# A change to a kernel

A Trainium2 kernel in raw Bass. Each change is traced through the code before it is run; then its result is given, and at the end why.

## The inputs

From the reference program:

~~~python
D_MODEL = 2048
BATCH = 1
SEQ = 1024
DEPTH = 1
D_MIX = D_MODEL
D_HGRN = D_MIX // 2
D_GLA = D_MIX - D_HGRN
HGRN_DK = 128
HGRN_HEADS = D_HGRN // HGRN_DK
HGRN_DV = D_HGRN // HGRN_HEADS
GLA_HEADS = 4
GLA_DK_TOTAL = D_GLA // 2
GLA_DK = GLA_DK_TOTAL // GLA_HEADS
GLA_DV = D_GLA // GLA_HEADS
GLA_GATE_RANK = 16
GLA_GATE_TAU = 16.0
PLE_DIM = 256
CHUNK = 64
EPS = 1e-6
IN_SPLITS = [D_HGRN, D_HGRN, D_HGRN, D_HGRN,
             GLA_DK_TOTAL, GLA_DK_TOTAL, D_GLA, D_GLA,
             GLA_GATE_RANK]
D_IN = sum(IN_SPLITS)
kernel_name = "hgrn2_gla_parallel_heads_ple"
_drawn_inputs = setup_inputs
def setup_inputs(seed: int = 0) -> dict:
    key = jax.random.key(seed)
    ks = jax.random.split(key, 16)
    f32 = jnp.float32
    nrm = lambda k, shape, s: (jax.random.normal(k, shape, f32) * s)
    gain = lambda k, shape: 1.0 + 0.02 * jax.random.normal(k, shape, f32)
    return {
        "x": jax.random.normal(ks[0], (BATCH, SEQ, D_MODEL), f32),
        "p": jax.random.normal(ks[1], (DEPTH, BATCH, SEQ, PLE_DIM), f32),
        "norm_mix_w": gain(ks[2], (DEPTH, D_MODEL)),
        "w_in": nrm(ks[3], (DEPTH, D_MODEL, D_IN), D_MODEL ** -0.5),
        "hgrn_lb": nrm(ks[4], (DEPTH + 1, D_HGRN), 0.1),
        "gla_gate_w2": nrm(ks[5], (DEPTH, GLA_GATE_RANK, GLA_DK_TOTAL), GLA_GATE_RANK ** -0.5),
        "gla_gate_b": nrm(ks[6], (DEPTH, GLA_DK_TOTAL), 0.01),
        "hgrn_norm_w": gain(ks[7], (DEPTH, D_HGRN)),
        "gla_norm_w": gain(ks[8], (DEPTH, D_GLA)),
        "w_out": nrm(ks[9], (DEPTH, D_MIX, D_MODEL), D_MIX ** -0.5),
        "ple_proj": nrm(ks[10], (DEPTH, PLE_DIM, D_MODEL), PLE_DIM ** -0.5),
        "ple_norm_w": gain(ks[11], (DEPTH, D_MODEL)),
        "ple_gate_norm_w": gain(ks[12], (DEPTH, D_MODEL)),
        "ple_gate_w": nrm(ks[13], (DEPTH, D_MODEL, D_MODEL), D_MODEL ** -0.5),
        "ple_gate_b": nrm(ks[14], (DEPTH, D_MODEL), 0.01),
        "final_norm_w": gain(ks[15], (D_MODEL,)),
    }
def setup_inputs(seed=0):
    import zlib
    import numpy as np
    out = dict(_drawn_inputs(seed))
    spreads = {}
    factors = {'norm_mix_w': 3.28,
     'hgrn_lb': 8.0,
     'gla_gate_b': 30.002,
     'hgrn_norm_w': 86.989,
     'gla_norm_w': 91.462,
     'ple_norm_w': 200.0,
     'ple_gate_norm_w': 64.0,
     'ple_gate_b': 200.0,
     'final_norm_w': 20.712}
    for name, (base, spread) in spreads.items():
        noise = np.random.default_rng([zlib.crc32(name.encode()), seed]).standard_normal(out[name].shape)
        drawn = base * np.exp(spread * noise) if base else spread * noise
        out[name] = __import__('jax').numpy.asarray(drawn.astype(out[name].dtype))
    for name, factor in factors.items():
        out[name] = (out[name] * factor).astype(out[name].dtype)
    return out
~~~

## The kernel

This version passes the check below. Parts that the changes do not touch are left out, as marked.

~~~python
from contextlib import ExitStack
import numpy as np
import concourse.bass as bass
from concourse import mybir
F32 = mybir.dt.float32
F32R = mybir.dt.float32r
U8 = mybir.dt.uint8
ALU = mybir.AluOpType
ACT = mybir.ActivationFunctionType
AX = mybir.AxisListType
P = 128
SEQ, D = 1024, 2048
KT = D // P
HALVES = 2
TH = SEQ // HALVES
C = 128
NC_ = TH // C
LEVELS = 7
NH, NG = 8, 4
HEADS = NH + NG
PLE = 256
# ... lines 22 to 27 left out
SLABS_H, SLABS_G = 4, 6
I_SLABS = NH * SLABS_H + NG * SLABS_G
E_SLABS, E_TILES = 2, KT
O_SLAB = I_SLABS + E_SLABS
G_SLAB = O_SLAB + KT
SLABS = G_SLAB + KT
E_TILE = I_SLABS
O_TILE = E_TILE + E_TILES
# ... lines 36 to 38 left out
SIGS = 3 * HEADS + KT
# ... lines 40 to 53 left out
class Steps:
# ... lines 55 to 65 left out
    def fresh(self):
        self.space()
        if self.n:
            self.eng.wait_ge(self.sem, self.n)
            self.eng.sem_clear(self.sem)
            self.n = 0
def build(nc, x, p, slabs, w_glr, w2, vec, lb_rows, masks, restart, ident_d, out, e_scratch):
    with ExitStack() as ctx:
# ... lines 74 to 77 left out
        act_hi = sb("act_hi", [P, KT, TH], F32R)
        act_lo = sb("act_lo", [P, KT, TH], F32R)
# ... lines 80 to 84 left out
        def unit(i, n=1):
            v = work[:, i:i + n, :]
            return v.rearrange("p n t -> p (n t)")
        v_feat = unit(0, 2)
        q_t, k_t, b_t = unit(2), unit(3), unit(4)
        qb, kt = unit(5), unit(6)
        junk = unit(5, 2)
        kt_pos = unit(7)
        v_pos = unit(8, 2)
# ... lines 94 to 99 stand in the diff
        mask_f32 = work[:, 17:21, :].rearrange("p n t -> p (n t)")[:, 0:LEVELS * TH // 2]
        glr_raw = work[:, 17:21, :].rearrange("p n t -> p (n t)")[:, 4 * TH - KT * RANK:]
        x_in = work[:, 0:16, :].rearrange("p (t a) n -> p t (a n)", t=4)
        glr_pos = x_lv[0]
        p_raw = unit(10, 2)
# ... lines 105 to 111 left out
        sq_sum = sb("sq_sum", [P, TH])
# ... lines 113 to 119 left out
        ident = sb("ident", [P, P])
        ones = sb("ones", [P, P])
        glr_w = sb("glr_w", [P, KT, 2 * RANK], F32R)
        state_h = sb("state_h", [P, NH * P])
        state_g = sb("state_g", [P, NG * 2 * P])
# ... lines 125 to 142 left out
        acc = [bank("acc0"), bank("acc1")]
        lv_ps = [bank("lv0"), bank("lv1")]
        so_ps = [bank("so0"), bank("so1")]
        tr_ps, ms_ps = bank("tr"), bank("ms")
# ... lines 147 to 160 left out
        acc_ready = sem("acc_ready")
        acc_free = [sem("acc_free0"), sem("acc_free1")]
# ... lines 163 to 169 left out
        qk_ready, dgps_ready, dg_ready = sem("qk_ready"), sem("dgps_ready"), sem("dg_ready")
        kttr_ready, ktpos_ready = sem("kttr_ready"), sem("ktpos_ready")
# ... lines 172 to 174 left out
        o_ready, o_copied, oss_ready = sem("o_ready"), sem("o_copied"), sem("oss_ready")
        ovar_ready, oy0_ready, on_ready = sem("ovar_ready"), sem("oy0_ready"), sem("on_ready")
        ontr_ready, y_ready = sem("ontr_ready"), sem("y_ready")
        p_loaded, ptr_ready, pT_hi, pT_lo = sem("p_loaded"), sem("ptr_ready"), sem("pT_hi"), sem("pT_lo")
        e_sq, e_added = sem("e_sq"), sem("e_added")
# ... lines 180 to 182 left out
        rows_ready, rvar_ready, ry0_ready = sem("rows_ready"), sem("rvar_ready"), sem("ry0_ready")
# ... lines 184 to 191 left out
        def tile_done(h, o):
            return h * TILES + (o + 3)
        def tile_free(h, half_no):
            return h * (TILES // 2) + (half_no + 2)
# ... lines 196 to 271 left out
        def _(pool):
# ... lines 273 to 283 left out
            for h in range(HALVES):
# ... lines 285 to 288 left out
                for k in range(KT - 2):
                    nc.gpsimd.tensor_copy(act_hi[:, k, :], feat[:, k, :]).then_inc(act_hi_ready, 1)
# ... lines 291 to 293 left out
        def _(pe):
# ... lines 295 to 298 left out
            def slab(h, s, par, half_no, hooks=None, act_from=None, last_use=False):
                hooks = hooks or {}
                pe.wait_ge(acc_free[par], h * (TILES // 2) + (half_no + 1))
                g = h * SLABS + s
                for k in range(KT):
                    if k % 8 == 0:
                        pe.wait_ge(w_hi_ready, g * 2 + (k // 8 + 1))
                        pe.wait_ge(w_lo_ready, g * 2 + (k // 8 + 3))
                    if act_from is not None:
                        pe.wait_ge(act_hi_ready, h * (3 * KT) + (act_from + k + 1))
                        pe.wait_ge(act_lo_ready, h * (3 * KT) + (act_from + k + 1))
                    cols = slice((k % 8) * P, (k % 8 + 1) * P)
                    last = passes(acc[par][:, :], w_hi[par][:, k // 8, cols], w_lo[par][:, k // 8, cols],
                                  act_hi[:, k, :], act_lo[:, k, :], k == 0, k == KT - 1)
                    if k == KT - 1:
                        last.then_inc(acc_ready, 1)
                    elif last_use and k % 4 == 3:
                        last.then_inc(act_free, 1)
                    if k in hooks:
                        hooks[k]()
            def v_transpose(R, nb, h, half_no):
                pe.wait_ge(glrt_ready, h + 1)
                pe.wait_ge(acc_free[nb - 1], tile_free(h, half_no))
                pe.wait_ge(y_ready, R + 1)
                for vb in range(nb):
                    for c in range(NC_):
                        last = nc.tensor.transpose((tr_ps, ms_ps)[vb][:, c * P:(c + 1) * P],
                                                   v_feat[:, vb * TH + c * C:vb * TH + (c + 1) * C], ident[:, :])
                last.then_inc(vtr_ready, 1)
            def k_transpose(R):
                pe.wait_ge(kt_ready, R + 1)
                pe.wait_ge(v_ready, R + 1)
                for c in range(NC_):
                    last = nc.tensor.transpose(tr_ps[:, c * P:(c + 1) * P], kt[:, c * C:(c + 1) * C], ident[:, :])
# ... lines 333 to 339 stand in the diff
                return so_ps[(c * nb) // NC_][:, (c * nb) % NC_ * P:((c * nb) % NC_ + nb) * P]
            def state_update(R, nb):
                pe.wait_ge(ktpos_ready, R + 1)
                pe.wait_ge(o_copied, R + 1)
                for c in range(NC_):
                    last = nc.tensor.matmul(so_view(nb, c), kt_pos[:, c * P:(c + 1) * P],
                                            v_pos[:, c * nb * P:(c + 1) * nb * P], start=True, stop=True)
                last.then_inc(su_ready, 1)
            def level(R, l):
                pe.wait_ge(lv_in, R * LEVELS + (l + 1))
                pe.wait_ge(masked, R * LEVELS + (l + 1))
                s = 1 << l
                for c in range(NC_):
                    xc = x_lv[l % 2][:, c * C:(c + 1) * C]
                    upper = xc.rearrange("p (n two s) -> p n two s", two=2, s=s)[:, :, 1, :]
                    last = nc.tensor.matmul(lv_ps[l % 2][:, c * 64:(c + 1) * 64].rearrange("p (n s) -> p n s", s=s),
                                            xc, upper, start=True, stop=True)
                last.then_inc(lv_ready, 1)
            def readout(R, nb):
                pe.wait_ge(masked, R * LEVELS + (LEVELS + 2))
                pe.wait_ge(s_ready, R + 1)
                pe.wait_ge(qb_ready, R + 1)
                for c in range(NC_):
                    nc.tensor.matmul(so_view(nb, c), attn[:, c * C:(c + 1) * C],
                                     v_pos[:, c * nb * P:(c + 1) * nb * P], start=True, stop=False)
                    last = nc.tensor.matmul(so_view(nb, c), qb[:, c * C:(c + 1) * C],
                                            s_in[:, c * nb * P:(c + 1) * nb * P], start=False, stop=True)
                last.then_inc(o_ready, 1)
            def o_transpose(R, nb, logit_no=None):
                pe.wait_ge(on_ready, R + 1)
                if logit_no is not None:
                    pe.wait_ge(ls_ready, logit_no)
                for vb in range(nb):
                    for c in range(NC_):
                        last = nc.tensor.transpose((tr_ps, ms_ps)[vb][:, c * P:(c + 1) * P],
                                                   on_pos[:, (c * nb + vb) * P:(c * nb + vb + 1) * P], ident[:, :])
                last.then_inc(ontr_ready, 1)
            def gate_logits(R, m):
                pe.wait_ge(dg_ready, R)
# ... lines 379 to 381 left out
            def levels(R, ls):
                return {k: (lambda l=l: level(R, l)) for k, l in ls}
            def hgrn_iteration(h, n, rec, first_hooks=None):
                r0 = h * HEADS + n
                hooks = first_hooks or [{}, {}, {}, {}]
                if rec:
                    R = r0 - 1
                    hooks[0] = {7: lambda: k_transpose(R), 15: lambda: state_update(R, 1)}
                    hooks[1] = levels(R, ((2, 0), (6, 1), (10, 2), (14, 3)))
                    hooks[2] = levels(R, ((2, 4), (6, 5), (10, 6)))
                    hooks[3] = {1: lambda: readout(R, 1), 11: lambda: o_transpose(R, 1)}
                hooks[3][15] = lambda: v_transpose(r0, 1, h, n * 2)
# ... lines 394 to 411 stand in the diff
            def transpose_x(h, k):
                if k >= len(ring):
                    pe.wait_ge(act_lo_ready, h * (3 * KT) + (k - len(ring) + 1))
                    pe.wait_ge(act_hi_ready, h * (3 * KT) + (k - len(ring) + 1))
                elif k == 0:
                    pe.wait_ge(xn_ready, h * 4 + 4)
                for t in range(4):
                    last = nc.tensor.transpose(ring[k % len(ring)][:, t * P:(t + 1) * P],
                                               x_in[:, t, k * P:(k + 1) * P], ident[:, :])
                last.then_inc(xt_ready, 1)
            def row_sums(h):
                pe.wait_ge(g2_ready, h * KT + KT)
                for t in range(4):
                    last = nc.tensor.matmul(ms_ps[:, t:t + 1], sq_sum[:, t * P:(t + 1) * P], ones[:, 0:1],
                                            start=True, stop=True)
                last.then_inc(fsum_ready, 1)
            def transpose_out(h, n):
# ... lines 429 to 431 left out
                for j in range(4):
                    last = nc.tensor.transpose(ring[n % 4][:, j * P:(j + 1) * P],
                                               feat[:, 4 * g + j, t * P:(t + 1) * P], ident[:, :])
                last.then_inc(ft_ready, 1)
            def glr_product(h):
# ... lines 437 to 439 left out
                for t in range(4):
                    cols = slice(t * 2 * RANK, (t + 1) * 2 * RANK)
                    for k in range(KT):
                        nc.tensor.matmul(ms_ps[:, cols], act_lo[:, k, t * P:(t + 1) * P], glr_w[:, k, :],
                                         start=(k == 0), stop=False)
                        last = nc.tensor.matmul(ms_ps[:, cols], act_hi[:, k, t * P:(t + 1) * P], glr_w[:, k, :],
                                                start=False, stop=(k == KT - 1))
                last.then_inc(glr_ready, 1)
            def glr_transpose(h):
                pe.wait_ge(glrpos_ready, h + 1)
                for t in range(4):
                    last = nc.tensor.transpose(tr_ps[:, t * P:(t + 1) * P], glr_pos[:, t * P:(t + 1) * P], ident[:, :])
                last.then_inc(glrtr_ready, 1)
            for k in range(len(ring)):
                transpose_x(0, k)
            for h in range(HALVES):
                hooks = [{k: (lambda k=k: transpose_x(h, k + len(ring))) for k in range(KT - len(ring))},
                         {15: lambda: glr_product(h)}, {}, {9: lambda: glr_transpose(h)}]
                if h:
                    hooks[1][2] = lambda: row_sums(h - 1)
                    for n, (j, k) in enumerate([(1, k) for k in (8, 10, 12, 14)]
                                               + [(2, k) for k in (4, 5, 7, 8, 10, 11, 13, 14)]
                                               + [(3, k) for k in (1, 3, 5, 7)]):
                        hooks[j][k] = lambda n=n: transpose_out(h - 1, n)
                hgrn_iteration(h, 0, False, hooks)
# ... lines 465 to 486 stand in the diff
                        pe.wait_ge(w_hi_ready, (h * SLABS + s) * 2 + 2)
                        pe.wait_ge(w_lo_ready, (h * SLABS + s) * 2 + 4)
                    pe.wait_ge(acc_free[par], h * (TILES // 2) + (o // 2 + 1))
                    cols = slice((e % 8) * P, (e % 8 + 1) * P)
                    for k in range(2):
                        last = passes(acc[par][:, :], w_hi[s % 2][:, k, cols], w_lo[s % 2][:, k, cols],
                                      act_hi[:, KT - 2 + k, :], act_lo[:, KT - 2 + k, :], k == 0, k == 1)
# ... lines 494 to 503 stand in the diff
                        def x_transpose(c=c, par=par):
                            pe.wait_ge(xb_loaded[par], (h * 8 + i) * 16 + 16)
                            pe.wait_ge(xt_copied, h * KT + (c + 1))
                            if first and par == 1:
                                pe.wait_ge(rvar_ready, h * 2 + 1)
                            for t in range(4):
# ... lines 510 to 516 stand in the diff
                    o_pair(i)
                o_pair(KT // 2 - 1, last=True)
                def g_pair(i, first=False, last=False):
                    for par in range(2):
                        hooks = {}
                        if first and par == 0:
                            def h_rows():
                                pe.wait_ge(h_added, h * KT + KT)
                                pe.wait_ge(xt_copied, h * KT + (KT + 2))
                                nc.tensor.matmul(ms_ps[:, :], ones[:, :], sq_sum[:, :], start=True,
                                                 stop=True).then_inc(rows_ready, 1)
                            hooks = {11: h_rows}
                        if last and par == 1 and h < HALVES - 1:
                            hooks = {k + 10: (lambda k=k: transpose_x(h + 1, k)) for k in range(len(ring))}
# ... lines 531 to 540 left out
        def _(act):
# ... lines 542 to 544 left out
            def split_weights(h, s, par, prev_tile):
                act.wait_ge(acc_ready, h * TILES + (prev_tile + 3))
                g = h * SLABS + s
                for j in range(2):
                    act.wait_ge(raw_loaded[j], g * 16 + 16)
                    nc.scalar.copy(w_hi[par][:, j, :], w_raw[j][:, :]).then_inc(w_hi_ready, 1)
            def softplus(h, no, src, ready_sem, ready_val, bias=None):
                act.wait_ge(ready_sem, ready_val)
                act.wait_ge(ls_ready, h * SIGS + (no + 1))
# ... lines 554 to 561 left out
            def rec_decays(R):
                act.wait_ge(kt_arg, R + 1)
                A(kt, kt, ACT.Exp).then_inc(kt_exp, 1)
                A(qb, b_t, ACT.Exp).then_inc(qb_exp, 1)
                A(e_last, b_t[:, C - 1:TH:C], ACT.Exp).then_inc(elast_ready, 1)
            def rec_level(R, l):
                act.wait_ge(lv_arg, R * LEVELS + (l + 1))
                A(x_lv[l % 2], x_lv[l % 2], ACT.Exp).then_inc(lv_exp, 1)
            def k_copy(R):
                act.wait_ge(kttr_ready, R + 1)
                nc.scalar.copy(kt_pos, tr_ps[:, :]).then_inc(ktpos_ready, 1)
                act.wait_ge(dgps_ready, R + 1)
                nc.scalar.copy(diag, ms_ps[:, 0:NC_]).then_inc(dg_ready, 1)
# ... lines 575 to 577 left out
            def v_copy(R, nb):
                act.wait_ge(vtr_ready, R + 1)
                v = v_pos[:, 0:NC_ * nb * P].rearrange("p (c b n) -> p c b n", b=nb, n=P)
                for vb in range(nb):
                    ins = nc.scalar.copy(v[:, :, vb, :], (tr_ps, ms_ps)[vb][:, :].rearrange("p (c n) -> p c n", n=P))
                    ins.then_inc(v_ready, 1) if vb == nb - 1 else st.mark(ins)
            def o_squares(R, nb):
                act.wait_ge(o_copied, R + 2)
# ... lines 586 to 593 left out
            def f_gate(h, n):
                softplus(h, n * 3, acc[1][:, :], acc_ready, tile_done(h, n * SLABS_H + 1))
                sigmoid(h, n * 3)
                act.wait_ge(f_ready, h * NH + (n + 1))
                A(t2, t2, ACT.Ln).then_inc(g_ready, 1)
            def hgrn_iteration(h, n):
                r0 = h * HEADS + n
# ... lines 601 to 616 left out
                split_weights(h, s + 3, 1, s + 1)
                rec_level(R, 6)
                f_gate(h, n)
                split_weights(h, s + 4, 0, s + 2)
                o_squares(R, 1)
# ... lines 622 to 628 stand in the diff
                sg = m * 3 + 3 * NH
                rec_decays(R)
                split_weights(h, s + 1, 1, s - 1)
                rec_level(R, 0)
                softplus(h, sg - 1, acc[1][:, :], acc_ready, tile_done(h, s - 1))
                sigmoid(h, sg - 1)
                k_copy(R)
                rec_level(R, 1)
                split_weights(h, s + 2, 0, s)
                v_copy_feat(h, s, 0, 0)
                for l in (2, 3, 4):
                    rec_level(R, l)
                split_weights(h, s + 3, 1, s + 1)
                rec_level(R, 5)
                v_copy_feat(h, s + 1, 1, 1)
                rec_level(R, 6)
                split_weights(h, s + 4, 0, s + 2)
                act.wait_ge(hv_ready, r0 + 1)
# ... lines 647 to 656 stand in the diff
                ins = A(ms_ps[:, :], work[:, bass.ds(c, 1), :].rearrange("p o n -> p (o n)"), ACT.Square,
                        accum_out=x_ss[:, bass.ds(c, 1)])
                ins.then_inc(xss_ready, 1) if last else st.mark(ins)
            def x_rsqrt(h):
                act.wait_ge(xvar_ready, h + 1)
# ... lines 662 to 664 left out
            def wait_act_free(h, stage_no, k):
                if k % 4 == 0:
                    if k < 12:
                        act.wait_ge(act_free, h * 6 + stage_no * 3 + (k // 4 + 1))
                    else:
                        act.wait_ge(acc_ready, tile_done(h, (G_TILE, TILES)[stage_no] - 1))
# ... lines 671 to 694 left out
            for h in range(HALVES):
                for k in range(KT):
# ... lines 697 to 699 left out
                    A(act_hi[:, k, :], ring[k % 5][:, :], ACT.Copy, scale=nmix[:, k:k + 1]).then_inc(act_hi_ready, 1)
# ... lines 701 to 709 left out
                nc.scalar.copy(glr_pos.rearrange("p (t n) -> p t n", t=4)[:, :, 0:2 * RANK],
                               ms_ps[:, 0:8 * RANK].rearrange("p (t n) -> p t n", t=4)).then_inc(glrpos_ready, 1)
# ... lines 712 to 717 left out
                nc.scalar.copy(glr_t[0:2 * RANK, :], tr_ps[0:2 * RANK, :]).then_inc(glrt_ready, 1)
                v_copy(h * HEADS, 1)
                st.fresh()
                with act.Fori(1, NH) as n:
                    hgrn_iteration(h, n)
# ... lines 723 to 744 stand in the diff
                        split_weights(h, O_SLAB, 0, E_TILE + 7)
                    act.wait_ge(acc_ready, tile_done(h, E_TILE + e))
                    if e >= 2:
                        act.wait_ge(e_stored[par], h * 128 + 16 * (e // 2))
                        act.wait_ge(e_added, h * E_TILES + (e - 1))
                    elif e == 0:
                        act.wait_ge(acc_free[1], tile_free(h, (I_SLABS - 1) // 2))
                    A((t1, t2)[par], acc[par][:, :], ACT.Square).then_inc(e_sq, 1)
# ... lines 753 to 759 stand in the diff
                act.wait_ge(acc_ready, tile_done(h, O_TILE - 1))
                act.wait_ge(act_hi_ready, h * (3 * KT) + (2 * KT - 2))
                for k in range(KT - 2, KT):
                    nc.scalar.copy(act_hi[:, k, :], feat[:, k, :]).then_inc(act_hi_ready, 1)
                rv = h * 2 + 1
# ... lines 765 to 769 left out
                def o_tile(i, par):
                    c = i * 2 + par
                    act.wait_ge(xbt_ready, h * KT + (c + 1))
                    nc.scalar.copy(xt_sb[par], (tr_ps, ms_ps)[par][:, :]).then_inc(xt_copied, 1)
                def h_square(i, par):
                    act.wait_ge(acc_free[par], tile_free(h, i + O_TILE // 2))
# ... lines 776 to 778 left out
                def split_h(k):
                    wait_act_free(h, 0, k)
                    act.wait_ge(h1_ready, h * KT + min(k + 1, KT))
                    A(act_hi[:, k, :], feat[:, k, :], ACT.Copy, scale=pgn[:, k:k + 1]).then_inc(act_hi_ready, 1)
# ... lines 783 to 835 left out
        def _(vec_e):
# ... lines 837 to 846 left out
            def log_sigmoid(h, no, src):
                vec_e.wait_ge(sp_ready, h * SIGS + (no + 1))
                st.wait()
                v.scalar_tensor_tensor(out=t2, in0=src, scalar=0.0, in1=t1, op0=ALU.min, op1=ALU.subtract
                                       ).then_inc(ls_ready, 1)
            def silu(h, sig_no, dst, src, scale, par):
                vec_e.wait_ge(sig_ready, h * SIGMOIDS + (sig_no + 1))
                v.scalar_tensor_tensor(out=dst, in0=src, scalar=scale, in1=t2, op0=ALU.mult, op1=ALU.mult
                                       ).then_inc(acc_free[par], 1)
            def rec_begin(R):
                b3 = b_t.rearrange("p (c n) -> p c n", n=C)
# ... lines 858 to 864 stand in the diff
            def level_arg(R, l):
                s = 1 << l
                blo, bup = halves_of(b_t, l)
                xlo, xup = halves_of(x_lv[l % 2], l)
                mid = blo[:, :, s - 1:s].to_broadcast([P, TH // (2 * s), s])
                st.mark(v.tensor_tensor(xlo, mid, blo, ALU.subtract))
                v.tensor_tensor(xup, bup, mid, ALU.subtract).then_inc(lv_arg, 1)
            def level_mul(R, l):
                vec_e.wait_ge(lv_exp, R * LEVELS + (l + 1))
                xlo, xup = halves_of(x_lv[l % 2], l)
                klo, _ = halves_of(k_t, l)
                _, qup = halves_of(q_t, l)
                st.mark(v.tensor_tensor(xlo, xlo, klo, ALU.mult))
                v.tensor_tensor(xup, xup, qup, ALU.mult).then_inc(lv_in, 1)
            def mask_level(R, l):
                vec_e.wait_ge(lv_ready, R * LEVELS + (l + 1))
                s = 1 << l
                st.space()
                st.wait()
                v.copy_predicated(halves_of(attn, l)[1], mask_sb[:, l, :].rearrange("p (n s) -> p n s", s=s),
                                  lv_ps[l % 2][:, 0:TH // 2].rearrange("p (n s) -> p n s", s=s)
                                  ).then_inc(masked, 1)
            def decayed(R):
                vec_e.wait_ge(kt_exp, R + 1)
                v.tensor_tensor(kt, kt, k_t, ALU.mult).then_inc(kt_ready, 1)
                vec_e.wait_ge(qb_exp, R + 1)
                v.tensor_tensor(qb, qb, q_t, ALU.mult).then_inc(qb_ready, 1)
            def state_chain(R, nb, state):
                w = nb * P
                st.mark(v.tensor_copy(s_in[:, 0:w], state))
                vec_e.wait_ge(su_ready, R + 1)
                vec_e.wait_ge(elast_ready, R + 1)
                for c in range(NC_):
                    st.wait()
                    dst = s_in[:, (c + 1) * w:(c + 2) * w] if c < NC_ - 1 else state
                    ps = so_ps[(c * nb) // NC_][:, (c * nb) % NC_ * P:((c * nb) % NC_ + nb) * P]
                    ins = v.scalar_tensor_tensor(out=dst, in0=s_in[:, c * w:(c + 1) * w], scalar=e_last[:, c:c + 1],
                                                 in1=ps, op0=ALU.mult, op1=ALU.add)
                    st.mark(ins) if c < NC_ - 1 else ins.then_inc(s_ready, 1)
            def o_copy(R, nb):
                w = nb * P
                vec_e.wait_ge(o_ready, R + 1)
                vec_e.wait_ge(dg_ready, R + 1)
# ... lines 908 to 960 left out
            def q_gate(h, n):
                log_sigmoid(h, n * 3 + 1, acc[0][:, :])
                silu(h, n * 3 + 1, q_t, acc[0][:, :], SCALE, 0)
                vec_e.wait_ge(acc_free[0], tile_free(h, n * 2 + 1))
            def g_first(h, i, par):
# ... lines 966 to 968 left out
                vec_e.wait_ge(acc_ready, tile_done(h, c + G_TILE))
                v.tensor_tensor(g_t, acc[par][:, :], r_h[:, :], ALU.mult).then_inc(acc_free[par], 1)
                vec_e.wait_ge(acc_free[par], tile_free(h, i + G_TILE // 2))
                v.tensor_scalar(g_t, g_t, gv[:, 0:1], None, ALU.add).then_inc(g_arg, 1)
            def g_rest(h, i, par):
# ... lines 974 to 976 left out
                v.scalar_tensor_tensor(out=g_m, in0=e_in[par], scalar=gv[:, 1:2], in1=r_e[:, :],
                                       op0=ALU.mult, op1=ALU.mult).then_inc(e_used, 1)
                vec_e.wait_ge(e_used, h * KT + (c + 1))
                log_sigmoid(h, c + 3 * HEADS, g_t)
                vec_e.wait_ge(sig_ready, h * SIGMOIDS + (c + (3 * NH + 2 * NG + 1)))
# ... lines 982 to 989 left out
                v.tensor_tensor(sq_sum[:, :], sq_sum[:, :], t1, ALU.add).then_inc(g2_ready, 1)
                vec_e.wait_ge(g2_ready, h * KT + (c + 1))
            def f_factors(h):
                vec_e.wait_ge(fsum_ready, h + 1)
                v.tensor_scalar(f_var, ms_ps[:, 0:4], 1.0 / D, EPS, ALU.mult, ALU.add).then_inc(fvar_ready, 1)
# ... lines 995 to 997 left out
            def f_scale(h, ns):
                for n in ns:
                    vec_e.wait_ge(ft_ready, h * 16 + (n + 1))
                    vec_e.wait_ge(out_stored[n % 4], h * 64 + (16 * (n // 4) + 16))
                    v.tensor_scalar(stage[n % 4], ring[n % 4][:, :], f_r[:, n // 4:n // 4 + 1], None, ALU.mult
                                    ).then_inc(ft_copied, 1)
            def rec_first(h, R, z_no, z_sig, z_dst):
                decayed(R)
                level_arg(R, 0)
# ... lines 1007 to 1013 stand in the diff
                mask_level(R, l)
                level_arg(R, l + 2)
                level_mul(R, l + 2)
            def hgrn_iteration(h, n):
                r0 = h * HEADS + n
# ... lines 1019 to 1024 left out
                vec_e.wait_ge(hv_ready, r0 + 1)
                f_gate(h, n)
                mask_level(R, LEVELS - 2)
                decay_sum(h, n)
                mask_level(R, LEVELS - 1)
                o_copy(R, 1)
                o_norm(R, 1)
# ... lines 1032 to 1038 stand in the diff
                s, sg, sig = m * SLABS_G + NH * SLABS_H, m * 3 + 3 * NH, m * 2 + 3 * NH
                head_constants(r0, m + NH, m)
                zb = rec_nb - 1
                rec_first(h, R, sg - 1, sig - 1, zs[:, zb * TH:(zb + 1) * TH])
                state_chain(R, rec_nb, state_h[:, (NH - 1) * P:NH * P] if rec_nb == 1
# ... lines 1044 to 1046 left out
                vec_e.wait_ge(lv_in, R * LEVELS + LEVELS)
                vec_e.wait_ge(acc_ready, tile_done(h, s + 2))
                v.tensor_copy(k_t, acc[0][:, :]).then_inc(acc_free[0], 1)
                for l in (LEVELS - 2, LEVELS - 1):
                    mask_level(R, l)
                vec_e.wait_ge(hv_ready, r0 + 1)
                vec_e.wait_ge(sp_ready, h * SIGS + (sg + 1))
# ... lines 1054 to 1056 left out
                vec_e.wait_ge(ls_ready, h * SIGS + (sg + 2))
                st.mark(v.tensor_tensor_scan(b_t, restart_sb[:, :], t2, 0.0, ALU.mult, ALU.add))
                st.wait()
                st.mark(v.tensor_scalar(b_t, b_t, 1.0 / TAU, None, ALU.mult))
                vec_e.wait_ge(acc_ready, tile_done(h, s + 3))
# ... lines 1062 to 1073 stand in the diff
            x_factors(0)
            for t in range(4):
                x_scale(t)
            vec_e.wait_ge(const_loaded, 16 * 6)
            st.mark(v.tensor_copy(mask_sb[:, :, :],
# ... lines 1079 to 1098 left out
            for h in range(HALVES):
# ... lines 1100 to 1114 left out
                vec_e.wait_ge(hv_ready, h * HEADS + 1)
# ... lines 1116 to 1124 left out
                        vec_e.wait_ge(s, h * 64 + 16)
                rec_begin(h * HEADS)
                st.fresh()
                with vec_e.Fori(1, NH) as n:
                    hgrn_iteration(h, n)
# ... lines 1130 to 1151 stand in the diff
                        vec_e.wait_ge(e_added, h * E_TILES + e)
# ... lines 1153 to 1172 stand in the diff
                def row_factors(no, dst):
                    vec_e.wait_ge(rows_ready, no)
                    v.tensor_scalar(t1, ms_ps[:, :], 1.0 / D, EPS, ALU.mult, ALU.add).then_inc(rvar_ready, 1)
                    st.mark(v.memset(sq_sum[:, :], 0.0))
                    vec_e.wait_ge(ry0_ready, no)
# ... lines 1178 to 1181 left out
                def h_tile(i, par):
                    c = i * 2 + par
                    vec_e.wait_ge(acc_ready, tile_done(h, c + O_TILE))
                    vec_e.wait_ge(xt_copied, h * KT + (c + 3))
                    v.tensor_tensor(h_sb[par], acc[par][:, :], xt_sb[par], ALU.add).then_inc(acc_free[par], 1)
                    vec_e.wait_ge(acc_free[par], tile_free(h, i + O_TILE // 2))
# ... lines 1188 to 1190 left out
                    v.tensor_tensor(sq_sum[:, :], sq_sum[:, :], (t1, t2)[par], ALU.add).then_inc(h_added, 1)
# ... lines 1192 to 1279 left out
~~~

## The check

Each version is built for the chip and then run in the instruction-level simulator with its race detector on. The run must end, and the outputs must be finite and agree with the reference within bounds. A version can fail by a data race, a semaphore race, a deadlock, NaN or inf, wrong values, a read of memory that it has not written, or a refusal by the build. The simulator fills memory that was never written with NaN and refuses most reads of bytes that still belong to an earlier tile.

## Change 1, to the kernel above

~~~diff
--- before.py
+++ after.py
@@ -94,6 +94,7 @@
         on_pos = unit(10, 2)
         zs = unit(12, 2)
         s_in = unit(14, 2)
+        qk = unit(21)
         attn = unit(16)
         t1, t2 = unit(17), unit(18)
         x_lv = [unit(19), unit(20)]
@@ -333,7 +334,7 @@
                 last.then_inc(kttr_ready, 1)
                 pe.wait_ge(qk_ready, R + 1)
                 for c in range(NC_):
-                    last = nc.tensor.matmul(ms_ps[:, c:c + 1], x_lv[1][:, c * C:(c + 1) * C], ones[:, 0:1],
+                    last = nc.tensor.matmul(ms_ps[:, c:c + 1], qk[:, c * C:(c + 1) * C], ones[:, 0:1],
                                             start=True, stop=True)
                 last.then_inc(dgps_ready, 1)
             def so_view(nb, c):
@@ -394,18 +395,38 @@
                 for j in range(SLABS_H):
                     slab(h, n * SLABS_H + j, j % 2, n * 2 + j // 2, hooks[j],
                          0 if (not rec and j == 0) else None)
-            def gla_iteration(h, m, rec_nb):
+            def gla_iteration(h, m, rec_nb, last=False):
                 r0 = h * HEADS + (m + NH)
                 R = r0 - 1
                 hooks = [{7: lambda: k_transpose(R), 15: lambda: state_update(R, rec_nb)},
                          levels(R, ((2, 0), (6, 1), (10, 2), (14, 3))),
                          levels(R, ((2, 4), (6, 5), (10, 6))),
                          {1: lambda: gate_logits(r0, m), 7: lambda: readout(R, rec_nb)},
-                         {13: lambda: o_transpose(R, rec_nb, (h * SIGS + (m * 3 + (3 * NH + 2))))},
-                         {11: lambda: v_transpose(r0, 2, h, m * 3 + NH * SLABS_H // 2)}]
+                         {13: lambda: o_transpose(R, rec_nb, (h * SIGS + (m * 3 + (3 * NH + 2))))}, {}]
+                def own_v():
+                    v_transpose(r0, 2, h, m * 3 + NH * SLABS_H // 2)
+                if last:
+                    hooks[4][11] = hooks[4].pop(13)
+                    hooks[4].update(levels(r0, ((14, 0),)))
+                    hooks[4][15] = own_v
+                    hooks[5] = levels(r0, ((1, 1), (6, 2), (11, 3), (15, 4)))
+                    hooks[5][3] = lambda: k_transpose(r0)
+                    hooks[5][9] = lambda: state_update(r0, 2)
+                    hooks[5][13] = lambda: transpose_p(h, r0)
+                else:
+                    hooks[5][11] = own_v
                 for j in range(SLABS_G):
                     slab(h, m * SLABS_G + (NH * SLABS_H + j), j % 2,
                          m * 3 + (NH * SLABS_H // 2 + j // 2), hooks[j])
+            def transpose_p(h, R):
+                pe.wait_ge(p_loaded, h * 16 + 16)
+                pe.wait_ge(ktpos_ready, R + 1)
+                pe.wait_ge(dg_ready, R + 1)
+                for k in range(2):
+                    for t in range(4):
+                        last = nc.tensor.transpose((tr_ps, ms_ps)[k][:, t * P:(t + 1) * P],
+                                                   p_raw[:, t * PLE + k * P:t * PLE + (k + 1) * P], ident[:, :])
+                    last.then_inc(ptr_ready, 1)
             pe.wait_ge(const_loaded, 16 * 6)
             pe.wait_ge(const_ready, 1)
             ring = [lv_ps[0], lv_ps[1], so_ps[0], so_ps[1], tr_ps]
@@ -465,22 +486,13 @@
                 with pe.Fori(1, NH) as n:
                     hgrn_iteration(h, n, True)
                 gla_iteration(h, 0, 1)
-                with pe.Fori(1, NG) as m:
+                with pe.Fori(1, NG - 1) as m:
                     gla_iteration(h, m, 2)
+                gla_iteration(h, NG - 1, 2, last=True)
                 R = h * HEADS + (HEADS - 1)
-                pe.wait_ge(p_loaded, h * 16 + 16)
-                pe.wait_ge(o_copied, R + 1)
-                for k in range(2):
-                    for t in range(4):
-                        last = nc.tensor.transpose(so_ps[k][:, t * P:(t + 1) * P],
-                                                   p_raw[:, t * PLE + k * P:t * PLE + (k + 1) * P], ident[:, :])
-                    last.then_inc(ptr_ready, 1)
-                k_transpose(R)
                 pe.wait_ge(pT_hi, h * 2 + 2)
                 pe.wait_ge(pT_lo, h * 2 + 2)
-                hooks = {e: (lambda l=l: level(R, l)) for e, l in ((1, 0), (3, 1), (4, 2), (6, 3), (7, 4), (9, 5), (10, 6))}
-                hooks[2] = lambda: state_update(R, 2)
-                hooks[12] = lambda: readout(R, 2)
+                hooks = {1: lambda: level(R, 5), 4: lambda: level(R, 6), 7: lambda: readout(R, 2)}
                 for e in range(E_TILES):
                     s, par, o = I_SLABS + e // 8, e % 2, E_TILE + e
                     if e % 8 == 0:
@@ -494,10 +506,10 @@
                     last.then_inc(acc_ready, 1)
                     if e in hooks:
                         hooks[e]()
-                o_transpose(R, 2)
-                pe.wait_ge(y_ready, h * HEADS + (HEADS + 1))
-                pe.wait_ge(e_added, h * E_TILES + E_TILES)
-                nc.tensor.matmul(ms_ps[:, :], ones[:, :], sq_sum[:, :], start=True, stop=True).then_inc(rows_ready, 1)
+                def e_rows():
+                    pe.wait_ge(y_ready, h * HEADS + (HEADS + 1))
+                    pe.wait_ge(e_added, h * E_TILES + E_TILES)
+                    nc.tensor.matmul(ms_ps[:, :], ones[:, :], sq_sum[:, :], start=True, stop=True).then_inc(rows_ready, 1)
                 def o_pair(i, first=False, last=False):
                     for par in range(2):
                         c = i * 2 + par
@@ -510,7 +522,11 @@
                                 ins = nc.tensor.transpose((tr_ps, ms_ps)[par][:, t * P:(t + 1) * P],
                                                           x_blk[par][:, t * P:(t + 1) * P], ident[:, :])
                             ins.then_inc(xbt_ready, 1)
-                        slab(h, c + O_SLAB, par, i + O_TILE // 2, {9: x_transpose},
+                        hooks = {9: x_transpose}
+                        if first and par == 0:
+                            hooks[1] = lambda: o_transpose(R, 2)
+                            hooks[8] = e_rows
+                        slab(h, c + O_SLAB, par, i + O_TILE // 2, hooks,
                              KT if (first and par == 0) else None, last and par == 1)
                 o_pair(0, True)
                 with pe.Fori(1, KT // 2 - 1) as i:
@@ -622,7 +638,7 @@
                 softplus(h, sg + 1, acc[0][:, :], acc_ready, tile_done(h, s + 2))
                 sigmoid(h, sg + 1)
                 v_copy(r0, 1)
-            def gla_iteration(h, m, rec_nb):
+            def gla_iteration(h, m, rec_nb, last=False):
                 r0 = h * HEADS + (m + NH)
                 R = r0 - 1
                 s = m * SLABS_G + NH * SLABS_H
@@ -647,10 +663,20 @@
                 softplus(h, sg, ms_ps[:, :], logit_ready, h * NG + (m + 1), bias=hv_now[:, 0:1])
                 split_weights(h, s + 5, 1, s + 3)
                 o_squares(R, rec_nb)
+                if last:
+                    rec_decays(r0)
+                    rec_level(r0, 0)
+                    rec_level(r0, 1)
+                    v_copy(r0, 2)
                 split_weights(h, s + 6, 0, s + 4)
                 softplus(h, sg + 1, acc[0][:, :], acc_ready, tile_done(h, s + 4))
                 sigmoid(h, sg + 1)
-                v_copy(r0, 2)
+                if last:
+                    k_copy(r0)
+                    for l in (2, 3, 4):
+                        rec_level(r0, l)
+                else:
+                    v_copy(r0, 2)
             ring = [lv_ps[0], lv_ps[1], so_ps[0], so_ps[1], tr_ps]
             def x_square(c, last):
                 st.wait()
@@ -723,22 +749,22 @@
                     st.fresh()
                 gla_iteration(h, 0, 1)
                 st.fresh()
-                with act.Fori(1, NG) as m:
+                with act.Fori(1, NG - 1) as m:
                     gla_iteration(h, m, 2)
                     st.fresh()
+                gla_iteration(h, NG - 1, 2, last=True)
+                st.fresh()
                 R = h * HEADS + (HEADS - 1)
                 sg = 3 * HEADS - 1
                 for k in range(2):
                     act.wait_ge(ptr_ready, h * 2 + (k + 1))
-                    nc.scalar.copy(act_hi[:, KT - 2 + k, :], so_ps[k][:, :]).then_inc(pT_hi, 1)
-                rec_decays(R)
-                rec_level(R, 0)
-                split_weights(h, I_SLABS + 1, 1, I_SLABS - 1)
+                    act.wait_ge(acc_ready, tile_done(h, I_SLABS - 1))
+                    nc.scalar.copy(act_hi[:, KT - 2 + k, :], (tr_ps, ms_ps)[k][:, :]).then_inc(pT_hi, 1)
+                rec_level(R, 5)
                 softplus(h, sg, acc[1][:, :], acc_ready, tile_done(h, I_SLABS - 1))
                 sigmoid(h, sg)
-                k_copy(R)
-                rec_level(R, 1)
-                after = {1: 2, 3: 3, 4: 4, 6: 5, 7: 6}
+                split_weights(h, I_SLABS + 1, 1, I_SLABS - 1)
+                after = {0: 6}
                 for e in range(E_TILES):
                     par = e % 2
                     if e == 8:
@@ -753,7 +779,7 @@
                     nc.scalar.copy(e_buf[par], acc[par][:, :]).then_inc(acc_free[par], 1)
                     if e in after:
                         rec_level(R, after[e])
-                    if e == 13:
+                    if e == 11:
                         o_squares(R, 2)
                 st.fresh()
                 act.wait_ge(y_ready, h * HEADS + (HEADS + 1))
@@ -858,7 +884,7 @@
                 st.wait()
                 v.tensor_tensor(kt.rearrange("p (c n) -> p c n", n=C), b3[:, :, C - 1:C].to_broadcast([P, NC_, C]),
                                 b3, ALU.subtract).then_inc(kt_arg, 1)
-                v.tensor_tensor(x_lv[1], q_t, k_t, ALU.mult).then_inc(qk_ready, 1)
+                v.tensor_tensor(qk, q_t, k_t, ALU.mult).then_inc(qk_ready, 1)
             def halves_of(t, l):
                 b4 = t.rearrange("p (n two s) -> p n two s", two=2, s=1 << l)
                 return b4[:, :, 0, :], b4[:, :, 1, :]
@@ -1007,7 +1033,6 @@
                 level_mul(R, 0)
                 log_sigmoid(h, z_no, acc[1][:, :])
                 silu(h, z_sig, z_dst, acc[1][:, :], 1.0, 1)
-                vec_e.wait_ge(dgps_ready, R + 1)
                 level_arg(R, 1)
                 level_mul(R, 1)
             def next_level(R, l):
@@ -1032,7 +1057,7 @@
                 q_gate(h, n)
                 y_out(R, 1, n - 1, 2)
                 rec_begin(r0)
-            def gla_iteration(h, m, rec_nb):
+            def gla_iteration(h, m, rec_nb, last=False):
                 r0 = h * HEADS + (m + NH)
                 R = r0 - 1
                 half = NH * SLABS_H // 2 + m * 3 if isinstance(m, int) else m * 3 + NH * SLABS_H // 2
@@ -1062,12 +1087,26 @@
                 v.tensor_scalar(q_t, acc[1][:, :], SCALE, None, ALU.mult).then_inc(acc_free[1], 1)
                 o_copy(R, rec_nb)
                 o_norm(R, rec_nb)
+                if last:
+                    vec_e.wait_ge(acc_free[1], tile_free(h, half + 1))
+                    rec_begin(r0)
+                    decayed(r0)
+                    level_arg(r0, 0)
+                    level_mul(r0, 0)
+                    level_arg(r0, 1)
+                    level_mul(r0, 1)
                 y_out(R, rec_nb, NH - 1 if rec_nb == 1 else (m - 1) * 2 + NH, 2 if rec_nb == 1 else 1)
                 log_sigmoid(h, sg + 1, acc[0][:, :])
                 vec_e.wait_ge(y_ready, R + 2)
                 silu(h, sig, zs[:, 0:TH], acc[0][:, :], 1.0, 0)
                 vec_e.wait_ge(acc_free[0], tile_free(h, half + 2))
-                rec_begin(r0)
+                if last:
+                    next_level(r0, 0)
+                    state_chain(r0, 2, state_g[:, m * 2 * P:(m + 1) * 2 * P])
+                    next_level(r0, 1)
+                    next_level(r0, 2)
+                else:
+                    rec_begin(r0)
             st.mark(v.memset(state_h[:, :], 0.0))
             st.mark(v.memset(state_g[:, :], 0.0))
             v.memset(ones[:, :], 1.0).then_inc(const_ready, 1)
@@ -1130,22 +1169,26 @@
                     st.fresh()
                 gla_iteration(h, 0, 1)
                 st.fresh()
-                with vec_e.Fori(1, NG) as m:
+                with vec_e.Fori(1, NG - 1) as m:
                     gla_iteration(h, m, 2)
                     st.fresh()
+                gla_iteration(h, NG - 1, 2, last=True)
                 R = h * HEADS + (HEADS - 1)
                 st.mark(v.tensor_copy(hv_rec[:, 0:3], hv_now[:, 0:3]))
                 for k in range(2):
                     vec_e.wait_ge(pT_hi, h * 2 + (k + 1))
-                    v.tensor_tensor(act_lo[:, KT - 2 + k, :], so_ps[k][:, :],
+                    v.tensor_tensor(act_lo[:, KT - 2 + k, :], (tr_ps, ms_ps)[k][:, :],
                                     act_hi[:, KT - 2 + k, :].bitcast(F32), ALU.subtract).then_inc(pT_lo, 1)
-                rec_first(h, R, 3 * HEADS - 1, 3 * NH + 2 * NG - 1, zs[:, TH:2 * TH])
+                next_level(R, 3)
+                log_sigmoid(h, 3 * HEADS - 1, acc[1][:, :])
+                silu(h, 3 * NH + 2 * NG - 1, zs[:, TH:2 * TH], acc[1][:, :], 1.0, 1)
                 def y_low(k):
                     vec_e.wait_ge(act_hi_ready, h * (3 * KT) + (KT + k + 1))
                     v.tensor_tensor(act_lo[:, k, :], feat[:, k, :], act_hi[:, k, :].bitcast(F32), ALU.subtract
                                     ).then_inc(act_lo_ready, 1)
                 st.mark(v.memset(sq_sum[:, :], 0.0))
-                after = {1: 0, 3: 1, 4: 2, 6: 3, 7: 4}
+                y_low_after = {3: range(0, 2), 4: range(2, 4), 6: range(4, 6), 7: range(6, 8), 8: range(8, 10),
+                               12: range(10, 12), 13: range(12, 14)}
                 for e in range(E_TILES):
                     vec_e.wait_ge(e_sq, h * E_TILES + (e + 1))
                     if e:
@@ -1153,20 +1196,16 @@
                     else:
                         st.wait()
                     v.tensor_tensor(sq_sum[:, :], sq_sum[:, :], (t1, t2)[e % 2], ALU.add).then_inc(e_added, 1)
-                    if e == 2:
-                        state_chain(R, 2, state_g[:, (NG - 1) * 2 * P:NG * 2 * P])
-                    if e in after:
-                        next_level(R, after[e])
-                    if e in (9, 10):
-                        mask_level(R, e - 4)
-                    if e == 13:
+                    if e == 0:
+                        next_level(R, 4)
+                    if e in (2, 5):
+                        mask_level(R, LEVELS - 2 + (e == 5))
+                    if e == 10:
                         o_copy(R, 2)
+                    if e == 11:
                         o_norm(R, 2)
-                    if e in (5, 8, 11, 12):
-                        for k in range((5, 8, 11, 12).index(e) * 3, (5, 8, 11, 12).index(e) * 3 + 3):
-                            y_low(k)
-                for k in range(12, KT - 2):
-                    y_low(k)
+                    for k in y_low_after.get(e, ()):
+                        y_low(k)
                 y_out(R, 2, 2 * (NG - 1) + NH, 1)
                 for k in range(KT - 2, KT):
                     y_low(k)
~~~

### Trace

1. The hunks in order.
 - `qk = unit(21)`: a new SBUF name. The matmul of `k_transpose` reads `qk` in place of `x_lv[1]`.
 - PE `gla_iteration(..., last)`: o_transpose, own V transpose, levels 0-4 of r0, k_transpose, state_update and new `transpose_p` move into slabs 4 and 5. Banks: tr, ms, so, lv.
 - PE main: `Fori(1, NG - 1)` plus a peeled last iteration. The E loop keeps levels 5, 6 and readout.
 - `e_rows` and `o_transpose(R, 2)` become hooks 8 and 1 of the first O slab.
 - ACT: rec_decays, levels 0-4, v_copy and k_copy move into the last iteration. pT copies read tr/ms. The square moves to e == 11.
 - DVE: `rec_begin` writes `qk`, the `dgps_ready` wait goes, the last iteration is extended, and the E loop is rescheduled.

2. Is `unit(21)` inside `work`, and does another name hold it during the mixing phase? The declaration of `work` and lines 105 to 111 are left out. Printed names reach unit 20 (`x_lv`) and no printed name takes 21. The bytes are written by DVE in `rec_begin` before PE's read, behind `qk_ready, R + 1`. Nothing printed contradicts the placement.

3. Does removing `vec_e.wait_ge(dgps_ready, R + 1)` expose anything? It protected `x_lv[1]` from `level_arg(R, 1)` while the diagonal matmul read it. That matmul now reads `qk`. The next write of `qk` is the next `rec_begin`, which follows `o_copy(R)`, which waits `dg_ready, R + 1`. ACT raises that after waiting `dgps_ready, R + 1`. Ordered.

4. `rec_begin(r0)` now comes before `y_out`. Its inputs are b_t, k_t and q_t. `vec_e.wait_ge(acc_free[1], tile_free(h, half + 1))` names tile s+3, whose copy wrote q_t. With m = 3, half = 16 + 9 = 25 and the value for h = 0 is 28. k_t was copied earlier on the same in-order engine, and `rec_begin` opens with `st.wait()` for b_t.
   Its output kt (unit 6) lies under `junk = unit(5, 2)`, likely used by `o_squares(R)`. The squares' statistics are consumed by `o_norm(R)`, which DVE runs first. ACT's write to qb comes after `kt_arg`, hence after them too. e_last is rewritten only after `kt_arg`, behind state_chain(R). Closed on printed order; the bodies of o_squares and o_norm are left out.

5. Hang test, slab 4 of the last iteration (R = 10, r0 = 11, h = 0).
   PE hook 11, o_transpose(R), needs on_ready and the logit's ls_ready; DVE gives both before `rec_begin(r0)`. Hook 14, level 0, needs lv_in >= 78, from `level_mul(r0, 0)`, which needs ACT's rec_decays and rec_level 0, placed after o_squares. Hook 15, own_v, needs y_ready >= 12. DVE reaches `y_out(R)` after level_mul 1, needing only ACT's rec_level 1 and ontr_ready from hook 11. ACT's v_copy then waits vtr_ready from hook 15. At k = 15 `last.then_inc(acc_ready, 1)` precedes the hook, so tile s+4 is reported. No cycle.

6. Slab 5. Its weights come from `split_weights(h, s + 5, 1, s + 3)`, before o_squares. Hook 1: lv_in 79, already given before y_out. Hook 3, k_transpose: kt_ready, v_ready, qk_ready, all reachable.
   ACT then runs the split of s+6, softplus, sigmoid and k_copy; DVE's log_sigmoid and silu interleave with these. DVE next_level 0 needs lv_ready of level 0 and lv_exp of level 2, which follows k_copy, which follows hook 3. Hook 6 waits for that lv_in. Hook 9, state_update, waits ktpos_ready and `o_copied, R + 1` with R = 11, given by o_copy(10). DVE's state_chain waits su_ready from hook 9. next_level 1 then feeds hook 11 (level 3), next_level 2 feeds hook 15 (level 4). ACT's levels 2, 3, 4 are in the same order. Progress holds.

7. Do lv banks conflict? Level l of r0 waits masked >= r0*7+l+1. Readout's demand of LEVELS + 2 implies an offset of two, so level 0 is promised only R's mask 5 by that wait, while R's mask 6 reads lv_ps[0]. The lv_in wait covers it: DVE increments lv_in for r0 after R's mask 6. Level 1 uses lv_ps[1], last read by mask 5. Closed.

8. Banks tr and ms: gate logits, o_transpose, own V, k_transpose, p. o_transpose waits on the logits' ls_ready. own_v waits y_ready, after y_out has read tr/ms. k_transpose waits v_ready. `transpose_p` waits ktpos_ready and dg_ready at r0+1, so both banks have been copied. ACT reads tr, ms after ptr_ready and DVE after pT_hi of the same k; while DVE reads tr ACT reads ms, two banks. The next writer is o_transpose(11), which follows on_ready, after DVE's pT_lo reads.

9. `p_raw = unit(10, 2)` is also `on_pos`. Its DMA's gate is left out; it must lie after o_transpose(10), which now comes at slab 4, hook 11, before the p read at slab 5, hook 13. Old code also needed p before the E tiles. A gate on tile I_SLABS-1 would hang, but no printed line shows one. o_norm(11) rewrites on_pos after DVE has passed pT_hi, so after the transposes. act_hi planes 14 and 15 are rewritten only after `acc_ready, tile_done(h, I_SLABS - 1)`; DVE's act_lo write follows pT_hi.

10. E loop. DVE next_level 3 raises lv_arg for level 5, ACT's first rec_level after pT. At e = 0 DVE runs next_level 4 and ACT rec_level 6. PE e = 1: level 5 needs mask 3. e = 4: level 6 needs mask 4. DVE masks 5 at e = 2 and 6 at e = 5. Readout at e = 7 needs both masks, s_ready and qb_ready, given earlier. o_copy at e = 10, o_squares on ACT at e = 11 (waiting o_copied), o_norm on DVE at e = 11 after its e_added. From DVE, ACT's e = 12 needs only e_added 11. No cycle.
    `y_low_after` gives k = 0..13, two each over seven entries, in order: 14 plus the two later ones is KT, matching the O slab's waits.

11. First O slab. k = 0 and 1 need planes 0 and 1 only; hook 1 gives ontr_ready, DVE's y_out follows its E loop, and ACT's planes 14, 15 follow y_ready. Hook 8 waits y_ready 13 and all 16 e_added before overwriting ms; hook 9 writes tr after that same y_ready. Planes 14 and 15 are asked for after hook 8. The par = 1 transpose still waits rvar_ready, protecting the rows in ms.

12. Forecast. No printed line yields a fault. The riskiest new access is the early r0 chain's use of shared tr/ms, closed by transpose_p's `ktpos_ready` and `dg_ready` waits together with v_ready and y_ready. What remains open is unseen: the size of `work` for unit 21, other aliases of it, and the p load's gate. A pass is expected.

Verdict before the run: it passes the check (chance of passing: 75 in 100).

### Result

The version passed the check.

## Why change 1 passed

A near version deadlocked:

~~~text
DeadlockException: Deadlock detected!
simulate(): machine quiescent with 33 timeline(s) still parked — deadlock:
  core 0 I-10712: parked on SemWait { wait: SyncWait { sync_type: semaphore, id: 156, ant_name: Some("lv_exp"), wait_mode: sem_ge_imm, wait_value: Some(83), wait_reg: None }, receive_overhead_ns: 7 }
  core 0 I-119: parked on SemWait { wait: SyncWait { sync_type: semaphore, id: 131, ant_name: Some("acc_free0"), wait_mode: sem_ge_imm, wait_value: Some(30), wait_reg: None }, receive_overhead_ns: 0 }
[cut]
~~~

From that version to this one:

~~~diff
--- before.py
+++ after.py
@@ -493,5 +493,5 @@
                 pe.wait_ge(pT_hi, h * 2 + 2)
                 pe.wait_ge(pT_lo, h * 2 + 2)
-                hooks = {2: lambda: level(R, 5), 5: lambda: level(R, 6), 8: lambda: readout(R, 2)}
+                hooks = {1: lambda: level(R, 5), 4: lambda: level(R, 6), 7: lambda: readout(R, 2)}
                 for e in range(E_TILES):
                     s, par, o = I_SLABS + e // 8, e % 2, E_TILE + e
@@ -761,8 +761,9 @@
                     act.wait_ge(acc_ready, tile_done(h, I_SLABS - 1))
                     nc.scalar.copy(act_hi[:, KT - 2 + k, :], (tr_ps, ms_ps)[k][:, :]).then_inc(pT_hi, 1)
+                rec_level(R, 5)
                 softplus(h, sg, acc[1][:, :], acc_ready, tile_done(h, I_SLABS - 1))
                 sigmoid(h, sg)
                 split_weights(h, I_SLABS + 1, 1, I_SLABS - 1)
-                after = {0: 5, 2: 6}
+                after = {0: 6}
                 for e in range(E_TILES):
                     par = e % 2
~~~

The easiest break is the hand-over between the moved level chain and the E loop. On the Vector queue `next_level(R, 3)` comes before the last `log_sigmoid` and `silu`. Its `level_mul` for level 5 waits `lv_exp` at R * LEVELS + 6, which for R = 11 is 83. The passing version gives that count from `rec_level(R, 5)`, placed straight after the two pT copies. It needs only `lv_arg`, which the Vector engine raises before it waits.

In the near version the same call stood in `after = {0: 5, 2: 6}`, behind E tile 0. There the Scalar engine first waits `acc_free[1]` at `tile_free(h, (I_SLABS - 1) // 2)`, 29 in half 0. Only the `silu` that follows `next_level(R, 3)` on the Vector queue supplies that. Each queue then waits for something behind the other's wait.

The message shows `lv_exp` at 83 and `acc_free0` at 30. The latter is the count that the Scalar copy of E tile 0 gives. Its waiter cannot be PE at e = 2, because PE would already stop at e = 1 on `acc_free[1]` at 29, which the same `silu` supplies; it is likely the store of that tile, whose lines are left out. The Scalar engine's own parked wait is cut. It is likely this `acc_free[1]` wait, or one inside `sigmoid`, whose body is left out; either precedes the call.

The rule comes from the code's waits, with the Trainium skill's PSUM page stating strict FIFO for these queues.

On a chip. No chip run of this version is shown, and a pass in the simulator leaves that open.

The trace in hindsight. The forecast was right. Step 10 decided it: it places level 5 as "ACT's first rec_level after pT", the order that breaks the cycle. But its "No cycle" was reached without testing E tile 0's `acc_free[1]` wait or the `silu` behind `next_level(R, 3)`, a pair that by itself closes the near version's cycle. The recounted values agree: 28 for `tile_free(h, half + 1)`, 78 and 79 for `lv_in`, and 14 planes in `y_low_after`. Steps 2, 4 and 9 rested partly on left-out lines: the size of `work`, the bodies of `o_squares` and `o_norm`, and the gate of the p load. The pass settles these for the simulator's check only.

To carry over. When a pipelined stage is moved ahead of a loop on one in-order queue, check that the call answering its wait on the other queue also precedes every wait that the first queue satisfies only later.
